# A change to a kernel

A Trainium2 kernel in raw Bass. Each change is traced through the code before it is run; then its result is given, and at the end why.

## The inputs

From the reference program:

~~~python
D_MODEL = 1024
BATCH = 1
SEQ = 256
DEPTH = 1
N_FOX_HEADS = 8
FOX_HEAD_DIM = 64
FOX_WIDTH = N_FOX_HEADS * FOX_HEAD_DIM
N_DIFF_HEADS = 4
DIFF_QK_DIM = 64
DIFF_V_DIM = 2 * DIFF_QK_DIM
DIFF_QK_WIDTH = N_DIFF_HEADS * 2 * DIFF_QK_DIM
DIFF_WIDTH = N_DIFF_HEADS * DIFF_V_DIM
MIX_WIDTH = FOX_WIDTH + DIFF_WIDTH
IN_SIZES = (FOX_WIDTH, FOX_WIDTH, FOX_WIDTH, N_FOX_HEADS,
            DIFF_QK_WIDTH, DIFF_QK_WIDTH, DIFF_WIDTH)
IN_WIDTH = sum(IN_SIZES)
IN_SPLITS = tuple(int(v) for v in np.cumsum(IN_SIZES)[:-1])
ROPE_THETA = 500000.0
ROPE_DIM = DIFF_QK_DIM // 4
D_FF = 2816
FFN_RESIDUAL_WEIGHT = 0.5
Q_BLOCK = 128
RMS_EPS = 1e-6
HG_HEADS = 8
HG_DK = 128
HG_DV = 128
HG_WIDTH = HG_HEADS * HG_DK
HG_CHUNK = 64
AT_HEADS = 8
AT_DH = 128
AT_WIDTH = AT_HEADS * AT_DH
MOBA_BLOCK = 256
MOBA_TOPK = 3
Q_CHUNK = 16
REL_BUCKETS = 32
REL_MAX_DIST = 128
D_FF_2 = -(-8 * D_MODEL // (3 * 256)) * 256
N_BRANCH = 2
NORM_EPS = 1e-6
IN_COLS = sum(IN_SIZES_2)
def setup_inputs(seed=0):
    out = dict(first_inputs(seed))
    for name, value in second_inputs(seed + 1).items():
        if name != "x":
            out[name + "_2"] = value
    return out
def setup_inputs(seed=0):
    import zlib
    import numpy as np
    out = dict(_drawn_inputs(seed))
    spreads = {}
    factors = {'ffn1_post_g': 3.858,
     'mix_post_g': 3.547,
     'fox_forget_b': 8.0,
     'diff_lambda_q1': 8.0,
     'diff_subln_g': 4.626,
     'ffn2_pre_g': 5.476,
     'ffn2_post_g': 7.928,
     'attn_norm_g_2': 5.625,
     'hg_out_norm_g_2': 8.0,
     'q_norm_g_2': 8.0,
     'k_norm_g_2': 8.0,
     'rel_bias_table_2': 5.003,
     'ffn_norm_g_2': 5.363}
    for name, (base, spread) in spreads.items():
        noise = np.random.default_rng([zlib.crc32(name.encode()), seed]).standard_normal(out[name].shape)
        drawn = base * np.exp(spread * noise) if base else spread * noise
        out[name] = __import__('jax').numpy.asarray(drawn.astype(out[name].dtype))
    for name, factor in factors.items():
        out[name] = (out[name] * factor).astype(out[name].dtype)
    return out
~~~

## The kernel

This version passes the check below. Parts that the changes do not touch are left out, as marked.

~~~python
from contextlib import ExitStack
import numpy as np
import concourse.bass as bass
from concourse import mybir
F32 = mybir.dt.float32
F32R = mybir.dt.float32r
BF16 = mybir.dt.bfloat16
U8 = mybir.dt.uint8
ALU = mybir.AluOpType
ACT = mybir.ActivationFunctionType
AX = mybir.AxisListType.X
P = 128
S = 256
TT = S // P
# ... lines 15 to 20 left out
RING = 3
PIECE = 2048
# ... lines 23 to 41 left out
N_WIN2 = N_FFN2 + FFN_PIECES
N_WHG = N_WIN2 + 36
N_WAT = N_WHG + 4
N_WOUT2 = N_WAT + 4
N_FFN3 = N_WOUT2 + 4
N_END = N_FFN3 + FFN_PIECES
T_FFN1, T_WIN, T_WOUT, T_FFN2, T_WIN2, T_WHG, T_WAT, T_WOUT2, T_FFN3 = range(9)
TURN_AFTER = {T_WOUT: N_WOUT, T_WAT: N_WHG, T_WOUT2: N_WAT}
BY_TILE, BY_HALF = [(0, 0), (0, 1), (1, 0), (1, 1)], [(0, 0), (1, 0), (0, 1), (1, 1)]
DIFF_FIRST = [(0, 1), (1, 1), (0, 0), (1, 0)]
FILLS = [DIFF_FIRST if u == T_WOUT else BY_HALF if u in (T_FFN1, T_WOUT2) else BY_TILE for u in range(9)]
C_ID, C_TRI, C_ONES, C_MASK, C_COS, C_SIN = 0, 128, 256, 384, 512, 528
C_END = 544
HG_FIRST, HG_LEAD, MOBA_FIRST = 24, 2, 56
MOBA_Q_SQUARES = [44, 46]
WIN_GROUPS = [1, 0]
DIFF_FROM, DIFF_LEAD, DIFF_BEHIND = 12, (4, 2), (5, 2, 2)
FOX_LEAD = (3, 3)
FOX_BEHIND = {4: (1, 2), 5: (2, 1), 6: (1, 1), 7: (0, 0)}
BY_B, BY_J = [(0, 0), (0, 1), (1, 0), (1, 1)], [(0, 0), (1, 0), (0, 1), (1, 1)]
RADIX = [1, 4, 16]
N_RADIX = len(RADIX)
QX, QY, QZ, QN = 0, 96, 160, 192
HG_BANK_USES = TT * (1 + 2 * N_RADIX)
R_LAM, R_FB, R_END = 0, 256, 264
G_TURN, G_QG, G_KG, G_GAM, G_END = 0, 72, 73, 74, 90
def constants():
    c = np.zeros((P, C_END), np.float32)
    row, col = np.arange(P)[:, None], np.arange(P)[None, :]
    c[:, C_ID:C_ID + P] = row == col
    c[:, C_TRI:C_TRI + P] = row <= col
    c[:, C_ONES:C_ONES + P] = 1.0
    c[:, C_MASK:C_MASK + P] = np.where(col > row, MASKED, 0.0)
    inv = np.float32(ROPE_THETA) ** (-np.arange(0, 16, 2, dtype=np.float32) / np.float32(16))
    ang = np.arange(S, dtype=np.float32)[:, None] * inv[None, :].astype(np.float32)
    for t in range(TT):
        c[:, C_COS + 8 * t:C_COS + 8 * t + 8] = np.cos(ang[t * P:(t + 1) * P])
        c[:, C_SIN + 8 * t:C_SIN + 8 * t + 8] = np.sin(ang[t * P:(t + 1) * P])
    lv = np.zeros((P, N_RADIX, QN), np.float32)
    for r, m in enumerate(RADIX):
        for i, (at, n) in enumerate(((QX, 3 * m), (QY, 2 * m), (QZ, m))):
            of_block = (np.arange(n * P // (4 * m)) // n)[None, :]
            lv[:, r, at:at + of_block.size] = (row // (4 * m) == of_block) & (row // m % 4 == i)
# ... lines 85 to 94 left out
def build(nc, x_d, wg_d, wu_d, wd_d, win_d, wout_d, win2_d, whg_d, wat_d, wout2_d,
          fixed_d, rows_d, post_d, rel_d, level_d, hot_d, out_d, row_d, skew_d):
    with ExitStack() as ctx:
        def sb(name, shape, dt=F32):
            return ctx.enter_context(nc.sbuf_tensor(name, shape, dt))
        def sem(name):
            return ctx.enter_context(nc.semaphore(name))
        level = sb("level", [P, N_RADIX, QN], U8)
# ... lines 103 to 151 left out
        tp = ctx.enter_context(nc.psum_tensor("tp", [P, 2, BLK], F32))
# ... lines 153 to 163 left out
        x_in = [sem(f"x_in{i}") for i in range(2 * TT)]
        part_in = [sem(f"part_in{i}") for i in range(4)]
        part_hi, part_lo, warm_ready, fixed_in = sem("part_hi"), sem("part_lo"), sem("warm_ready"), sem("fixed_in")
        head_in, bias_parts_in, tail_in = sem("head_in"), sem("bias_parts_in"), sem("tail_in")
        raw_in = [sem(f"raw_in{s}") for s in range(RING)]
        hi_ready, lo_ready, piece_used = sem("hi_ready"), sem("lo_ready"), sem("piece_used")
        row_product, row_copied, row_padded = sem("row_product"), sem("row_copied"), sem("row_padded")
        row_out, rows_spread, bias_in, post_in = sem("row_out"), sem("rows_spread"), sem("bias_in"), sem("post_in")
        dve_setup, act_setup = sem("dve_setup"), sem("act_setup")
        src_ready, turn_full, turn_scaled = sem("src_ready"), sem("turn_full"), sem("turn_scaled")
        act_hi_ready, act_lo_ready = sem("act_hi_ready"), sem("act_lo_ready")
        row_sums, head_squares, head_sums = sem("row_sums"), sem("head_squares"), sem("head_sums")
        rstd_ready, pool_step, dve_step = sem("rstd_ready"), sem("pool_step"), sem("dve_step")
        post_gained = sem("post_gained")
        sil_ready, h_ready, hT_full = sem("sil_ready"), sem("h_ready"), sem("hT_full")
        hT_hi_ready, hT_lo_ready = sem("hT_hi_ready"), sem("hT_lo_ready")
        block_full, gate_sum, up_sum = sem("block_full"), sem("gate_sum"), sem("up_sum")
        gate_scaled, sil_scaled, rstd_turned, rstd_row = (
            sem("gate_scaled"), sem("sil_scaled"), sem("rstd_turned"), sem("rstd_row"))
        acc_bank, gu_first, x_half, post_mean = sem("acc_bank"), sem("gu_first"), sem("x_half"), sem("post_mean")
        evac_a, evac_d = sem("evac_a"), sem("evac_d")
        gate_rows, gate_copied = sem("gate_rows"), sem("gate_copied")
        gate_product, gate_abs, gate_log = sem("gate_product"), sem("gate_abs"), sem("gate_log")
        log_f_ready, decay_sum, aug_ready, padded = (
            sem("log_f_ready"), sem("decay_sum"), sem("aug_ready"), sem("padded"))
        lb_in, lb_exp, lam_in, lam_exp = sem("lb_in"), sem("lb_exp"), sem("lam_in"), sem("lam_exp")
        roped, moba_normed = sem("roped"), sem("moba_normed")
        qkT_full, qT_ready, kT_ready = sem("qkT_full"), sem("qT_ready"), sem("kT_ready")
        scores_done, logits_ready = sem("scores_done"), sem("logits_ready")
        max_found, nmax_ready, exp_done = sem("max_found"), sem("nmax_ready"), sem("exp_done")
        rden_ready, lam_scaled, other_scaled = sem("rden_ready"), sem("lam_scaled"), sem("other_scaled")
        pT_full, pT_a, pT_d, pv_done, o_out = sem("pT_full"), sem("pT_a"), sem("pT_d"), sem("pv_done"), sem("o_out")
# ... lines 196 to 202 stand in the diff
        EXTRA = {}
        for f in (N_FFN1, N_FFN2, N_FFN3):
            EXTRA[f + FFN_PIECES - 1] = 0
        for n in (N_WIN, N_FFN2, N_WIN2, N_FFN3):
            EXTRA[n], EXTRA[n + 1] = 1, 2
        extra_hi = [proj_rounded[:, 0, TOEP:TOEP + PIECE], proj_rounded[:, 0, 4128:4128 + PIECE],
                    proj_rounded[:, 1, 4128:4128 + PIECE]]
        extra_lo = [proj_rounded[:, 1, TOEP:TOEP + PIECE], proj_rounded[:, 0, 4128 + PIECE:4128 + 2 * PIECE],
                    proj_rounded[:, 1, 4128 + PIECE:4128 + 2 * PIECE]]
        def split_weights(k):
            if k in EXTRA:
                return extra_hi[EXTRA[k]], extra_lo[EXTRA[k]]
            return whi[:, k % RING, :], wlo[:, k % RING, :]
        def slot_former(k):
# ... lines 217 to 224 left out
        def pair(p):
            return (1, 0, 2)[p // 4], p % 4
        def score_banks(p):
            return tp if p in (4, 6) else gu
        def late(p):
            return score_banks(p)[:, 0, :]
        def early(p):
            return score_banks(p)[:, 1, 0:S]
        def o_place(p, h, t):
            if pair(p)[0] == 0:
                return score_banks(p)[:, 1, S + (2 * h + t) * 64:S + (2 * h + t + 1) * 64]
            return gu[:, 0, (2 * h + t) * P:(2 * h + t + 1) * P]
        def wout_banks(b):
            return (acc[:, 0, :, :], tp)[b]
# ... lines 239 to 245 stand in the diff
                out.append(list(range(q, q + n)))
                q += n
            if p % 4 == 3:
                out[2] = []
            return out
        def halves(quarters):
            return [q // 2 for q in quarters if q % 2]
        def logits(p):
            return dec_sb[:, :, :] if p % 2 else tmp[:, :, 0:3 * P]
        def win_place(b, t):
            if b < 3:
                return proj[:, t, DQ + b * BLK:DQ + (b + 1) * BLK]
            if b < 5:
                return heads(proj[:, t, (b - 3) * 8 * AUG:(b - 2) * 8 * AUG], 8)[:, :, 0:64]
            return proj[:, t, FV:FV + BLK]
        def fill_bank(u, i):
            if u == T_WOUT:
# ... lines 263 to 275 left out
        POST = 58
        norms = []
        for name in ("pre0", "post0", "pre1", "diff", "post1", "pre2", "post2", "pre3", "moba_q", "moba_k", "hg",
# ... lines 279 to 281 left out
            elif name in ("moba_q", "moba_k"):
# ... lines 283 to 306 left out
        def block_decay(r, t):
            if r == 0:
                return xs[:, t, :]
            at = 512 * t + (None, 0, 384, 480)[r]
            return post[:, at:at + (D >> 2 * r)]
        def to_block_end(r, t):
            if r == 0:
                return tmp[:, t, :]
            at = 512 * t + (None, 256, 448)[r]
            return post[:, at:at + (D >> 2 * r + 1)]
        def hg_queries(t):
            return proj[:, t, G0:G0 + 8 * QN].rearrange("p (h n) -> p h n", h=8)
        def product_n(r, t, hh):
            return TT + 4 * r + 2 * t + hh + 1
# ... lines 321 to 323 left out
        def _(sp):
# ... lines 325 to 329 left out
            def gate_up(f, k, r, c, j):
                dst = raw[:, k % RING, :].rearrange("p (k n) -> p k n", k=4)
                load(k, r, [(dst[:, :, w * FC:(w + 1) * FC],
                             m.rearrange("(k p) n -> p k n", p=P)[:, 4 * j:4 * j + 4, bass.ds(c * FC, FC)])
                            for w, m in enumerate((wg_d[f], wu_d[f]))])
# ... lines 335 to 342 left out
            def x_part(t, h):
                sp.dma_start(x[:, t, h * BLK:(h + 1) * BLK], x_d[t * P:(t + 1) * P, h * BLK:(h + 1) * BLK])\
                  .then_inc(x_in[2 * t + h], 16)
            def half_piece(j, a):
                dst = raw[:, j, :].rearrange("p (k n) -> p k n", k=4)
                for w, m in enumerate((wg_d[0], wu_d[0])):
# ... lines 349 to 351 left out
            def first_pieces():
                x_part(0, 0)
                half_piece(0, 0)
                x_part(1, 0)
                half_piece(0, 1)
                x_part(0, 1)
                half_piece(1, 0)
                x_part(1, 1)
# ... lines 360 to 385 left out
            def two_blocks(w, n0, order):
                for n, (b, j) in enumerate(order):
# ... lines 388 to 400 left out
            for n, group in enumerate(WIN_GROUPS):
# ... lines 402 to 421 left out
        def _(pe):
            def three(out, hi, lo, w_hi, w_lo, start, stop, after_first=None):
                pe.matmul(out, hi, w_hi, start=start, stop=False)
                if after_first is not None:
                    after_first()
                pe.matmul(out, hi, w_lo, start=False, stop=False)
                return pe.matmul(out, lo, w_hi, start=False, stop=stop)
            def half(k, r, banks, j, t, u=None, tiles=range(4), first_j=0, after_first=None):
# ... lines 430 to 432 left out
                for a in tiles:
                    hi, lo = (place[:, a, :] for place in turned_place(u, t, j))
                    mm = three(banks[:, t, :], hi, lo,
# ... lines 436 to 460 left out
            def fills(u, src, *which):
                for i in which:
                    fill(u, i, src)
# ... lines 464 to 473 left out
            def first_block():
# ... lines 475 to 479 left out
                def product(j, t, a):
                    w_hi, w_lo = (w.rearrange("p (k n) -> p k n", k=4)[:, a, :] for w in split_weights(j))
                    hi, lo = (place[:, a, :] for place in turned_place(u, t, j))
                    return three(gu[:, t, :], hi, lo, w_hi, w_lo, start=j == 0 and a == 0, stop=j == 1 and a == 3)
# ... lines 484 to 532 left out
            def ffn(f, n0, u_next):
# ... lines 534 to 571 left out
                def last_down(k, t):
# ... lines 573 to 575 left out
                    for b in range(2):
                        for a in range(2):
# ... lines 578 to 581 left out
                            if t and u_next is not None and b == 0:
# ... lines 583 to 619 left out
            def turn_qk(p):
                kind, i = pair(p)
                for n in range(2):
                    for h in range(1 if kind == 1 else 2):
                        for t in range(TT):
                            if kind == 0:
                                src = proj[:, t, ((FQ, FK)[n] + (2 * i + h) * AUG):((FQ, FK)[n] + (2 * i + h + 1) * AUG)]
                            else:
                                col = (DQ, DK)[n] + i * P if kind == 1 else (AQ, AK)[n] + i * S + h * P
                                src = proj[:, t, col:col + P]
                            mm = pe.transpose(turned[0:src.shape[1], n, h * S + t * P:h * S + (t + 1) * P], src, idn)
                mm.then_inc(qkT_full, 1)
            def scores(p):
                kind = pair(p)[0]
                pe.wait_ge(qT_ready, p + 1)
# ... lines 635 to 642 stand in the diff
                for h in range(2):
                    q = (qd_sb if kind == 1 else q_sb)[0:rows_used, h, :]
                    k = k_sb[0:rows_used, 0 if kind == 1 else h, :]
                    lt, el = late(p)[:, h * S:(h + 1) * S], early(p)[:, h * P:(h + 1) * P]
                    mm = pe.matmul(lt, q[:, P:S], k, start=True, stop=kind == 2)
                    if kind < 2:
                        mm = pe.matmul(lt[:, P:S], id16[:, :], mask16[:, :], start=False, stop=True)
                    mm = pe.matmul(el, q[:, 0:P], k[:, 0:P], start=True, stop=kind == 2)
                    if kind < 2:
                        mm = pe.matmul(el, id16[:, :], mask16[:, :], start=False, stop=True)
                mm.then_inc(scores_done, 1)
            def turn_weights(p):
                pe.wait_ge(exp_done, p + 1)
                for h in range(2):
                    for n in range(3):
                        mm = pe.transpose(turned[:, h, n * P:(n + 1) * P], e_sb[:, h, n * P:(n + 1) * P], idn)
                mm.then_inc(pT_full, 1)
            def values(p):
                kind, i = pair(p)
                if p >= 2:
                    pe.wait_ge(o_out, p - 1)
# ... lines 664 to 675 left out
            def diff_and_fox():
                left = [(h, a) for h in range(DIFF_FROM, 24) for a in range(4)]
                def behind(n):
                    for _ in range(n):
                        h, a = left.pop(0)
                        block_half(N_WIN, 0, h, tiles=[a])
                units = [(t, a) for t in range(TT) for a in range(4)]
                def products(n):
                    for _ in range(n):
                        t, a = units.pop(0)
                        filled(T_WOUT, t + 1)
                        half(N_WOUT, 0, wout_banks(0), 1, t, tiles=[a], first_j=1)
                behind(DIFF_LEAD[0])
# ... lines 689 to 692 left out
                behind(DIFF_LEAD[1])
                for p in range(4):
                    scores(p)
                    behind(DIFF_BEHIND[0])
                    turn_weights(p)
                    behind(DIFF_BEHIND[1])
# ... lines 699 to 704 left out
                    behind(DIFF_BEHIND[2])
                scores(4)
                turn_qk(5)
                behind(FOX_LEAD[0])
                pe.wait_ge(src_ready, TT)
                fills(T_WOUT, from_proj(MIX), 0, 1)
                behind(FOX_LEAD[1])
                for p in range(4, 8):
# ... lines 713 to 718 left out
                    products(FOX_BEHIND[p][0])
                    if p == 7:
                        pe.wait_ge(o_out, 7)
# ... lines 722 to 726 left out
                    products(FOX_BEHIND[p][1])
# ... lines 728 to 731 left out
            def hg_turn(t):
# ... lines 733 to 735 left out
                for n, col in enumerate((HF, HQ)):
# ... lines 737 to 740 left out
            def hg_diagonal(t):
# ... lines 742 to 746 left out
                mm.then_inc(hg_prod, 1)
            def hg_four(r, t, hh):
                if hh == 0:
                    pe.wait_ge(hg_built, TT * r + t + 1)
                    pe.wait_ge(hg_spread, TT * r + t + 1)
                    pe.wait_ge(hg_k, TT * r + t + 1)
                pe.wait_ge(hg_copied, product_n(r, t, hh) - 2)
# ... lines 754 to 757 left out
                mm.then_inc(hg_prod, 1)
            def hg_wide_level(t):
                pe.wait_ge(hg_q, TT * N_RADIX + t + 1)
                pe.wait_ge(hg_k, TT * N_RADIX + t + 1)
# ... lines 762 to 765 left out
                mm.then_inc(hg_prod, 1)
            def hg_across():
                pe.wait_ge(hg_q, TT * (N_RADIX + 1) + 1)
                pe.wait_ge(hg_k, TT * (N_RADIX + 1) + 1)
                pe.wait_ge(hg_wide, 1)
# ... lines 771 to 773 left out
                mm.then_inc(hg_prod, 1)
            def hg_values(t):
                pe.wait_ge(hg_copied, HG_BANK_USES)
                pe.wait_ge(hg_wide, t + 1)
# ... lines 778 to 828 left out
            pe.wait_ge(o_out, 8)
            fills(T_WOUT, from_proj(MIX), 2, 3)
            half(N_WOUT + 1, 0, wout_banks(1), 1, 1, first_j=1)
            filled(T_WOUT, 3)
            for b in range(2):
                half(N_WOUT + 2 + b, 0, wout_banks(b), 0, 0, first_j=1).then_inc(acc_bank, 1)
            filled(T_WOUT, 4)
# ... lines 836 to 861 left out
            for r in range(N_RADIX):
# ... lines 863 to 884 left out
            for t in range(TT):
                pe.wait_ge(src_ready, TT + t + 1)
                fills(T_WHG, from_proj(HQ), 2 * t, 2 * t + 1)
# ... lines 888 to 896 left out
            for j in range(2):
                for t in range(TT):
                    half(N_WHG + 2 + j, 0, acc[:, :, 1, :], j, t, T_WHG)
                    if (j, t) == (0, 1):
                        pe.wait_ge(o_out, 12)
                        fills(T_WAT, from_proj(AQ), 0, 1)
                    elif (j, t) == (1, 0):
                        fills(T_WAT, from_proj(AQ), 2, 3)
# ... lines 905 to 910 left out
            for j in range(2):
                for t in range(TT):
                    if j and not t:
                        pe.wait_ge(src_ready, 2 * TT + 1)
                        fills(T_WOUT2, from_proj(HI), 0, 1)
# ... lines 916 to 918 left out
            for b in range(2):
                for t in range(TT):
                    half(N_WOUT2 + b, 0, acc[:, :, b, :], 0, t, T_WOUT2)
                    if b == 0 and t == 1:
                        pe.wait_ge(src_ready, 2 * TT + 2)
                        fills(T_WOUT2, from_proj(HI), 2, 3)
# ... lines 925 to 936 left out
        def _(act):
            def hi(k, r=0):
                act.wait_ge(raw_in[k % RING], landed(k, r))
                if isinstance(r, int) and k >= RING and k not in EXTRA:
                    act.wait_ge(piece_used, slot_former(k) + 1 + 3 * r)
                elif k >= RING and k not in EXTRA:
                    act.wait_ge(piece_used, k - RING + 1 + 3 * r)
                act.activation(split_weights(k)[0], raw[:, k % RING, :], ACT.Copy).then_inc(hi_ready, 1)
            def fills(u, *which):
                if u in TURN_AFTER:
                    act.wait_ge(piece_used, TURN_AFTER[u])
                for i in which:
                    f = turn_n(u) + i
                    act.wait_ge(turn_scaled, f + 1)
                    act.activation(turned_place(u, *FILLS[u][i])[0], heads(tmp[:, f % 2, :], 4), ACT.Copy)\
                       .then_inc(act_hi_ready, 1)
# ... lines 953 to 961 left out
            def acc_sums(m, t, b):
                await_bank(act, m, t, b)
                act.wait_ge(row_sums, row_n(f"post{m}", t, b) - 1)
                at = POST + 2 * t + b
                act.activation(junk[:, b * BLK:(b + 1) * BLK], total(m, t, b), ACT.Square,
                               accum_out=sums[:, at:at + 1]).then_inc(row_sums, 1)
            def norms_between(m, u, n1):
                if u in (T_WIN, T_WIN2):
                    hi(n1 + 2)
# ... lines 971 to 973 left out
                fills(u, 0)
                if m < 3:
                    acc_sums(m, 1, 0)
                fills(u, 1)
# ... lines 978 to 980 left out
                if u in (T_FFN2, T_FFN3):
                    hi(n1 + 2)
                fills(u, 2)
                if u in (T_FFN2, T_FFN3):
                    load_table(3 if u == T_FFN2 else 4, ACT.Silu)
                fills(u, 3)
                x_sums(m + 1, 1)
            def ffn(f, n0, n1):
# ... lines 989 to 1010 left out
                hi(n0 + 3)
                hi(n0 + 4)
# ... lines 1013 to 1018 left out
                hi(n0 + 5)
                silu(1, 0)
                silu(1, 1)
                hi(n0 + 6)
                act.wait_ge(piece_used, n0 + 5)
                hidden(1, 0)
                hidden(1, 1)
                hi(n0 + 7)
                with act.Fori(2, NC - 1) as c:
                    silu(c, 0)
                    hi(n0 + 8, c - 2)
                    silu(c, 1)
                    hi(n0 + 9, c - 2)
                    hidden(c, 0)
                    hidden(c, 1)
                    hi(n0 + 10, c - 2)
                last = n0 + 3 * NC - 1
                hi(last)
# ... lines 1037 to 1045 stand in the diff
                act.wait_ge(piece_used, used)
                src = block_banks(g)[:, 0, :]
                act.activation(dst, heads(src, 8) if len(dst.shape) == 3 else src, ACT.Copy, scale=rstd[:, 0:1])\
                   .then_inc(evac_a, 1)
            def block_out(n0, g0, h):
                j = h // 2
                if h % 2 and j % 2:
                    b = j // 2
                    evac(g0 + b, n0 + j + 1, win_place(b, 0) if g0 == 0 else proj[:, 0, b * BLK:(b + 1) * BLK])
            def next_hi(n0, g0, h):
                if h % 2:
                    hi(n0 + h // 2 + RING)
            def after(n0, g0, h):
                block_out(n0, g0, h)
                next_hi(n0, g0, h)
# ... lines 1061 to 1084 left out
            def weights_out(p):
                act.wait_ge(pT_full, p + 1)
                if p:
                    act.wait_ge(pv_done, p)
                act.activation(pT_sb[:, 0, :], turned[:, 0, 0:3 * P], ACT.Copy).then_inc(pT_a, 1)
            def diff_and_fox():
                def squares(i):
                    act.wait_ge(o_out, i + 1)
                    for t in range(TT):
                        src = proj[:, t, MIX + BLK + i * P:MIX + BLK + (i + 1) * P]
                        n = 2 * i + t
                        ins = act.activation(junk[:, n * P:(n + 1) * P], src, ACT.Square, accum_out=sums[:, 2 + n:3 + n])
                    ins.then_inc(head_sums, 1)
# ... lines 1098 to 1103 left out
                weights_out(0)
# ... lines 1105 to 1107 left out
                weights_out(1)
# ... lines 1109 to 1113 left out
                weights_out(2)
# ... lines 1115 to 1120 left out
                weights_out(3)
# ... lines 1122 to 1126 left out
                fills(T_WOUT, 0)
                block_out(N_WIN, 0, 23)
                fills(T_WOUT, 1)
                for p in range(4, 8):
                    weights_out(p)
# ... lines 1132 to 1137 left out
            def attention_between(p0, n0, g0, h0):
# ... lines 1139 to 1141 left out
                for p in range(p0, p0 + 4):
# ... lines 1143 to 1147 left out
                    weights_out(p)
# ... lines 1149 to 1177 left out
            fills(T_FFN1, 0)
            for a in range(1, 4):
                first_hi(0, a, 1)
            fills(T_FFN1, 1)
            first_hi(1, 0, 2)
            fills(T_FFN1, 2)
            x_sums(0, 0)
            first_hi(1, 2, 2)
            fills(T_FFN1, 3)
            hi(2)
# ... lines 1188 to 1207 left out
            hi(N_WOUT + 3)
            fills(T_WOUT, 2, 3)
            hi(N_FFN2)
            hi(N_FFN2 + 1)
# ... lines 1212 to 1215 left out
            with act.Fori(0, 2) as i:
                for b in range(3):
                    hi(N_WIN2 + 3 + 2 * b, 2 * i)
                    evac(6 + b, N_WIN2 + 2 + 2 * b + 6 * i, proj[:, 0, bass.ds(b * BLK + i * (3 * BLK), BLK)])
                    hi(N_WIN2 + 4 + 2 * b, 2 * i)
# ... lines 1221 to 1232 left out
            h = HG_FIRST + 8
            def along(h):
                after(N_WIN2, 6, h)
                if h in MOBA_Q_SQUARES:
                    t = MOBA_Q_SQUARES.index(h)
                    act.wait_ge(hg_k, 2 * TT)
                    act.wait_ge(hg_q, 2 * TT)
                    act.wait_ge(hg_tot, TT)
                    act.wait_ge(evac_a, 16)
                    act.wait_ge(evac_d, 16)
                    act.activation(xs[:, t, :], proj[:, t, AQ:AQ + D], ACT.Square).then_inc(head_squares, 1)
            def spread(r, t):
                act.wait_ge(hg_q, TT * r + t + 1)
                if r:
# ... lines 1247 to 1256 stand in the diff
                h += 1
                spread(0, t)
            for r in range(N_RADIX):
                for t in range(TT):
                    for hh in range(2):
                        along(h)
                        h += 1
                    if r < N_RADIX - 1:
                        spread(r + 1, t)
                    if r == 0:
                        along(h)
                        h += 1
            n = HG_BANK_USES + TT
            for t in range(TT):
                act.wait_ge(hg_prod, HG_BANK_USES + t + 1)
                act.activation(attnT[0:64, 2 * t, :, 64:P], heads(acc[0:64, t, 0, :], 8), ACT.Copy).then_inc(hg_wide, 1)
                along(h)
# ... lines 1274 to 1276 left out
            act.wait_ge(hg_prod, n + 1)
# ... lines 1278 to 1298 left out
            fills(T_WHG, 0, 1)
            fills(T_WHG, 2, 3)
# ... lines 1301 to 1305 left out
            hi(N_WHG + 3)
            hi(N_WAT)
            fills(T_WAT, 0, 1, 2, 3)
            for k in range(4):
                hi(N_WAT + 1 + k)
            fills(T_WOUT2, 0, 1)
            hi(N_WOUT2 + 1)
            hi(N_WOUT2 + 2)
            fills(T_WOUT2, 2, 3)
            hi(N_WOUT2 + 3)
            act.wait_ge(src_ready, 2 * TT + 2)
            hi(N_FFN3)
            hi(N_FFN3 + 1)
# ... lines 1319 to 1321 left out
        def _(pool):
            steps = [0]
            def link(ins):
                steps[0] += 1
                ins.then_inc(pool_step, 1)
# ... lines 1327 to 1364 left out
            pool.dma_start(post[:, 0:N_RADIX * QN], level_d).then_inc(tail_in, 16)
# ... lines 1366 to 1387 left out
            for t in range(TT):
                pool.wait_ge(hg_f, t + 1)
                for r in range(N_RADIX):
# ... lines 1391 to 1395 left out
                    ins = pool.tensor_tensor(whole, f[:, :, 0:1], end[:, :, 0:1], ALU.mult)
                    if r < N_RADIX - 1:
                        link(ins)
                ins.then_inc(hg_tot, 1)
            norm("moba_q")
            norm("moba_k")
            for t in range(TT):
                v = heads(proj[:, t, AK:AK + D], 8)
                ins = pool.tensor_tensor(v, v, per(rstd[:, 42 + 8 * t:50 + 8 * t], P), ALU.mult)
            ins.then_inc(moba_normed, 1)
# ... lines 1406 to 1415 left out
        def _(dve):
            steps = [0]
            def link(ins):
                steps[0] += 1
                ins.then_inc(dve_step, 1)
# ... lines 1421 to 1425 left out
            def half_lo(k, b):
                dve.wait_ge(hi_ready, k + 1)
                w_hi, w_lo = (w[:, b * PIECE // 2:(b + 1) * PIECE // 2] for w in split_weights(k))
                ins = dve.tensor_tensor(w_lo, raw[:, k % RING, b * PIECE // 2:(b + 1) * PIECE // 2], w_hi.bitcast(F32),
                                        ALU.subtract)
                if b:
                    ins.then_inc(lo_ready, 1)
            def fill_scaled(u, i):
# ... lines 1434 to 1437 left out
                at = G_TURN + 8 * u + 4 * FILLS[u][i][1]
                dve.tensor_tensor(heads(tmp[:, f % 2, :], 4), heads(fill_bank(u, i), 4),
                                  per(cols[:, at:at + 4], P), ALU.mult).then_inc(turn_scaled, 1)
            def fill_rest(u, i):
                f = turn_n(u) + i
                dve.wait_ge(act_hi_ready, f + 1)
                hi, rest = turned_place(u, *FILLS[u][i])
                dve.tensor_tensor(rest, heads(tmp[:, f % 2, :], 4), hi.bitcast(F32), ALU.subtract)\
                   .then_inc(act_lo_ready, 1)
            def fills(u, *which):
                for first in which[::2]:
                    for i in (first, first + 1):
                        fill_scaled(u, i)
                    for i in (first, first + 1):
                        fill_rest(u, i)
# ... lines 1453 to 1465 left out
            def mean(m, t):
                at = POST + 2 * t
                dve.wait_ge(row_sums, row_n(f"post{m}", t, 1))
                dve.scalar_tensor_tensor(out=post_ms[:, t:t + 1], in0=sums[:, at:at + 1], scalar=EPS * D,
                                         in1=sums[:, at + 1:at + 2], op0=ALU.add, op1=ALU.add).then_inc(post_mean, 1)
# ... lines 1471 to 1482 left out
            def norms_between(m, u, n1):
                if m == 3:
                    residual(m, 0, 0)
                    residual(m, 0, 1)
                    lo(n1 + 1)
                else:
                    lo(n1 + 1)
# ... lines 1490 to 1502 left out
                lo(n1 + 2)
            def ffn(f, n0, n1):
# ... lines 1505 to 1560 left out
                if n1 is not None:
                    lo(n1)
# ... lines 1563 to 1584 left out
            def k_out(p):
# ... lines 1586 to 1589 left out
                elif kind == 0:
# ... lines 1591 to 1594 left out
            def late_maxima(p):
                dve.wait_ge(scores_done, p + 1)
                n = 4 * (p % 2)
                dve.tensor_reduce(mx[:, n:n + 2], heads(late(p), 2), AX, ALU.max)
# ... lines 1599 to 1621 left out
            def weights_out(p):
                dve.wait_ge(exp_done, p + 1)
                n = 6 * (p % 2)
                dve.reciprocal(rden[:, n:n + 4], den[:, :]).then_inc(rden_ready, 1)
                dve.wait_ge(rden_ready, p + 1)
                if pair(p)[0] == 1:
                    dve.tensor_scalar(rden[:, n + 4:n + 6], rden[:, n + 1:n + 4:2], lam[:, 5:6], None, ALU.mult)\
                       .then_inc(lam_scaled, 1)
                dve.wait_ge(pT_full, p + 1)
                if p:
                    dve.wait_ge(pv_done, p)
                dve.tensor_copy(pT_sb[:, 1, :], turned[:, 1, 0:3 * P]).then_inc(pT_d, 1)
            def output(p):
# ... lines 1635 to 1638 left out
                if kind == 1:
                    dve.wait_ge(lam_scaled, i + 1)
                    for t in range(TT):
                        r = n + 4 + (0 if t else 1)
                        ins = dve.tensor_scalar(tmp[:, 0, t * P:(t + 1) * P], o[1][t], rden[:, r:r + 1], None, ALU.mult)
                    ins.then_inc(other_scaled, 1)
                    dve.wait_ge(other_scaled, i + 1)
                for t in range(TT):
                    for h in range(1 if kind == 1 else 2):
                        r = rden[:, n + (0 if t else 2) + h:n + (0 if t else 2) + h + 1]
                        col = (MIX + i * P + 64 * h, MIX + BLK + i * P, AQ + i * S + h * P)[kind]
                        if kind == 1:
                            ins = dve.scalar_tensor_tensor(out=proj[:, t, col:col + P], in0=o[0][t], scalar=r,
                                                           in1=tmp[:, 0, t * P:(t + 1) * P], op0=ALU.mult, op1=ALU.subtract)
                        else:
                            wid = 64 if kind == 0 else P
                            ins = dve.tensor_scalar(proj[:, t, col:col + wid], o[h][t], r, None, ALU.mult)
                ins.then_inc(o_out, 1)
            def diff_and_fox():
                def normed(i):
                    dve.wait_ge(rstd_ready, norm_n("diff", i))
                    for t in range(TT):
                        d = proj[:, t, MIX + BLK + i * P:MIX + BLK + (i + 1) * P]
                        ins = dve.tensor_scalar(d, d, rstd[:, 2 + 2 * i + t:3 + 2 * i + t], None, ALU.mult)
                        if i == 3:
                            ins.then_inc(src_ready, 1)
# ... lines 1665 to 1668 left out
                weights_out(0)
# ... lines 1670 to 1674 left out
                weights_out(1)
# ... lines 1676 to 1680 left out
                weights_out(2)
                k_out(3)
                output(2)
                block_out(N_WIN, 0, 19)
                maxima(3)
                next_lo(N_WIN, 0, 17)
                normed(1)
                weights_out(3)
                normed(2)
                k_out(4)
                output(3)
                maxima(4)
                k_out(5)
                normed(3)
                next_lo(N_WIN, 0, 19)
                fill_scaled(T_WOUT, 0)
# ... lines 1697 to 1713 stand in the diff
                        maxima(p + 1, late_found=True)
                    output(p)
                    if p < 7:
                        half_lo(N_WOUT + 2, p - 5)
            def attention_between(p0, n0, g0, h0, also=lambda p: None):
                block_out(n0, g0, h0 - 1)
                k_out(p0)
                put_off = [h0 - 1]
                for p in range(p0, p0 + 4):
                    here = [[h for h in halves(q) if h % 2] for q in laid(p, 2 * h0)]
                    maxima(p)
                    for h in put_off:
                        next_lo(n0, g0, h)
                    if p > p0:
# ... lines 1728 to 1730 left out
                    put_off = here[0] + here[1]
                    weights_out(p)
# ... lines 1733 to 1737 left out
                    if p < p0 + 3 and put_off:
                        next_lo(n0, g0, put_off.pop(0))
                    for h in here[2]:
                        block_out(n0, g0, h)
                        put_off.append(h)
                also(p0 + 3)
                return put_off
# ... lines 1745 to 1753 left out
            def first_setup():
# ... lines 1755 to 1758 left out
                dve.tensor_copy(level[:, :, :].rearrange("p l n -> p (l n)"), post[:, 0:N_RADIX * QN])
# ... lines 1760 to 1762 left out
                g = cols[:, G_TURN + 8 * T_WOUT + 4:G_TURN + 8 * T_WOUT + 8]
# ... lines 1764 to 1794 left out
            for n in range(2):
                q1, k1 = (rows[:, R_LAM + (2 * n + a) * 64:R_LAM + (2 * n + a + 1) * 64] for a in range(2))
                ins = dve.tensor_tensor_reduce(tmp[:, 0, n * 64:(n + 1) * 64], q1, k1, 1.0, 0.0, ALU.mult, ALU.add,
                                               lam[:, n:n + 1])
            ins.then_inc(lam_in, 1)
            dve.wait_ge(gate_product, 1)
            for t in range(TT):
                ins = dve.scalar_tensor_tensor(out=lf[:, 1, t, :], in0=tp[:, 0, 16 * t + 8:16 * t + 16],
                                               scalar=rstd[:, t:t + 1], in1=rows[:, R_FB:R_FB + 8], op0=ALU.mult, op1=ALU.add)
            link(ins)
            for t in range(TT):
                ins = dve.scalar_tensor_tensor(out=lf[:, 0, t, :], in0=tp[:, 0, 16 * t:16 * t + 8],
                                               scalar=rstd[:, t:t + 1], in1=lf[:, 1, t, :], op0=ALU.mult, op1=ALU.add)
            link(ins)
# ... lines 1809 to 1816 left out
            link(dve.tensor_tensor(lam[:, 4:5], lam[:, 2:3], lam[:, 3:4], ALU.subtract))
            dve.tensor_scalar(lam[:, 5:6], lam[:, 4:5], LAM_INIT, None, ALU.add)
            dve.wait_ge(gate_log, 2)
            dve.scalar_tensor_tensor(out=lf[:, 4, :, :], in0=lf[:, 0, :, :], scalar=0.0, in1=lf[:, 3, :, :],
                                     op0=ALU.min, op1=ALU.subtract).then_inc(log_f_ready, 1)
            dve.memset(qd_sb, 0.0).then_inc(padded, 1)
            for h in range(4, 11):
                after(N_WIN, 0, h)
                if h == 9:
                    dve.wait_ge(decay_sum, 1)
                    dve.wait_ge(evac_a, 2)
                    c = tp[:, 1, 0:16].rearrange("p (t h) -> p t h", t=TT)
                    q2, k2 = (proj[:, :, a:a + 8 * AUG].rearrange("p t (h n) -> p t h n", h=8) for a in (FQ, FK))
                    dve.tensor_scalar(q2[:, :, :, 64], c, 8.0, None, ALU.mult)
                    dve.tensor_scalar(k2[:, :, :, 65], c, -1.0, None, ALU.mult)
# ... lines 1832 to 1839 stand in the diff
            norms_between(2, T_WIN2, N_WIN2)
            dve.wait_ge(rstd_ready, norm_n("pre3", 1))
            with dve.Fori(0, 2) as i:
                for b in range(3):
                    lo(N_WIN2 + 3 + 2 * b, 2 * i)
                    evac(6 + b, N_WIN2 + 2 + 2 * b + 6 * i, proj[:, 1, bass.ds(b * BLK + i * (3 * BLK), BLK)])
                    lo(N_WIN2 + 4 + 2 * b, 2 * i)
            for t in range(TT):
                dve.wait_ge(hg_sig, t + 1)
                f, k = heads(xs[:, t, :], 8), heads(proj[:, t, HF:HF + D], 8)
                link(dve.tensor_tensor(f, f, per(lb[:, 7, :], P), ALU.mult))
                dve.tensor_tensor(f, f, per(lb[:, 6, :], P), ALU.add).then_inc(hg_f, 1)
                dve.tensor_tensor(k, k, per(lb[:, 7, :], P), ALU.mult).then_inc(hg_k, 1)
                dve.wait_ge(hg_f, t + 1)
                after(N_WIN2, 6, HG_FIRST + 1 + 4 * t)
                if t == 0:
                    after(N_WIN2, 6, HG_FIRST + 3)
            after(N_WIN2, 6, HG_FIRST + 7)
            h = HG_FIRST + 8
            def of_q(r, t, at, n):
                return hg_queries(t)[:, :, at:at + n * P // 4].rearrange("p h (b n) -> p h b n", n=n * RADIX[r])
# ... lines 1861 to 1877 stand in the diff
                dve.wait_ge(hg_built, TT * r + t + 1)
                q = in_blocks(proj[:, t, HQ:HQ + D], m)
                dve.tensor_tensor(q[:, :, :, m:4 * m], of_q(r, t, QX, 3), decays(r, t, 0, 3 * m), ALU.mult).then_inc(hg_q, 1)
            def decay_keys(r, t):
                m = RADIX[r]
                dve.wait_ge(hg_tot, t + 1)
                dve.wait_ge(hg_prod, product_n(r, t, 1))
                dve.wait_ge(hg_k, TT * r + t + 1)
                k = proj[:, t, HF:HF + D].rearrange("p (b four m) -> p b four m", four=4, m=m)
                end = to_block_end(r, t).rearrange("p (b two) -> p b two", two=2)
                f = block_decay(r, t).rearrange("p (b four) -> p b four", four=4)
                dve.tensor_tensor(k[:, :, 0:2, :], k[:, :, 0:2, :],
                                  end.rearrange("p b (two o) -> p b two o", o=1).to_broadcast([P, D // (4 * m), 2, m]), ALU.mult)
                dve.tensor_tensor(k[:, :, 2, :], k[:, :, 2, :], f[:, :, 3:4].to_broadcast([P, D // (4 * m), m]), ALU.mult)                   .then_inc(hg_k, 1)
            def decay_across():
                last = HG_BANK_USES
                dve.wait_ge(hg_prod, last + 1)
                dve.wait_ge(hg_k, TT * (N_RADIX + 1))
                k = proj[:, 0, HF:HF + D].rearrange("p (h two m) -> p h two m", two=2, m=64)[:, :, 0, :]
                of_tile = [block_decay(N_RADIX, t).rearrange("p (h two) -> p h two", two=2) for t in range(TT)]
                dve.tensor_tensor(k, k, of_tile[0][:, :, 1:2].to_broadcast([P, 8, 64]), ALU.mult).then_inc(hg_k, 1)
                dve.wait_ge(hg_prod, last + 2)
                dve.wait_ge(hg_q, TT * (N_RADIX + 1))
                q = proj[:, 1, HQ:HQ + D].rearrange("p (h two m) -> p h two m", two=2, m=64)[:, :, 1, :]
                dve.tensor_tensor(q, q, of_tile[1][:, :, 0:1].to_broadcast([P, 8, 64]), ALU.mult).then_inc(hg_q, 1)
            def keep_diagonal(t):
                dve.wait_ge(hg_prod, t + 1)
                dve.tensor_tensor(attnT[:, 2 * t, :, :], heads(acc[:, t, :, :].rearrange("p b n -> p (b n)"), 8),
                                  idn.rearrange("p (o n) -> p o n", o=1).to_broadcast([P, 8, P]), ALU.mult)                   .then_inc(hg_copied, 1)
            def keep_four(r, t, hh):
                m = RADIX[r]
                dve.wait_ge(hg_prod, product_n(r, t, hh))
                found = acc[:, hh, :, :].rearrange("p b (two n) -> p (b two) n", two=2)
                to = attnT[:, 2 * t, 4 * hh:4 * hh + 4, :].rearrange("p h n -> p (h n)").rearrange("p (b n) -> p b n", n=4 * m)
                for i, at in enumerate((QX, QY, QZ)):
                    wide = (3 - i) * P // 4
                    ins = dve.copy_predicated(to[:, :, (i + 1) * m:4 * m],
                                              level[:, r:r + 1, at:at + wide].to_broadcast([P, 4, wide]),
                                              found[:, :, at:at + wide])
                    if i < 2:
                        link(ins)
                ins.then_inc(hg_copied, 1)
            def square_sums(name, t):
                dve.wait_ge(head_squares, head_n(name, t) - head_n("diff", 3))
                at = {"moba_q": 26, "moba_k": 42, "hg": 10}[name] + 8 * t
                dve.tensor_reduce(sums[:, at:at + 8], heads(xs[:, t, :], 8), AX, ALU.add).then_inc(head_sums, 1)
            def along(h):
                after(N_WIN2, 6, h)
                if h in MOBA_Q_SQUARES:
                    square_sums("moba_q", MOBA_Q_SQUARES.index(h))
            for t in range(TT):
                dve.wait_ge(hg_prod, t + 1)
# ... lines 1930 to 1952 stand in the diff
                along(h)
                h += 1
            for t in range(TT):
                square_sums("moba_k", t)
            after(N_WIN2, 6, h)
            for t in range(TT):
                dve.wait_ge(rstd_ready, norm_n("moba_q", t))
                v = heads(proj[:, t, AQ:AQ + D], 8)
                ins = dve.tensor_tensor(v, v, per(rstd[:, 26 + 8 * t:34 + 8 * t], P), ALU.mult)
                if t:
                    ins.then_inc(moba_normed, 1)
                square_sums("hg", t)
                after(N_WIN2, 6, h + 1 + t)
            for t in range(TT):
# ... lines 1967 to 1982 left out
            fills(T_WHG, 0, 1)
            for h in left:
                next_lo(N_WIN2, 6, h)
            fills(T_WHG, 2, 3)
# ... lines 1987 to 2003 left out
            fills(T_WAT, 0, 1, 2, 3)
# ... lines 2005 to 2009 left out
            fills(T_WOUT2, 0, 1)
# ... lines 2011 to 2013 left out
            fills(T_WOUT2, 2, 3)
# ... lines 2015 to 2022 left out
def kernel(**inputs):
# ... lines 2024 to 2043 left out
    for f, names in enumerate((("ffn1_w_gate", "ffn1_w_up", "ffn1_w_down"),
# ... lines 2045 to 2071 left out
~~~

## The check

Each version is built for the chip and then run in the instruction-level simulator with its race detector on. The run must end, and the outputs must be finite and agree with the reference within bounds. A version can fail by a data race, a semaphore race, a deadlock, NaN or inf, wrong values, a read of memory that it has not written, or a refusal by the build. The simulator fills memory that was never written with NaN and refuses most reads of bytes that still belong to an earlier tile. The race detector takes semaphore waits and drains, with what follows from them, as order. Queue order serves between TensorE's matmuls and transposes, except in the row-tile case below; on another engine it does not order a compute instruction's write after an earlier compute instruction's read, whatever the distance. It also counts as data races, when nothing orders them, two engines on one PSUM bank and 32-partition quadrant, reads included; two matmuls from different row tiles of one tiling mode into one bank and quadrant; and two Pool instructions in which different Q7 cores both read or both write the same 16 partitions, the cores being counted from each operand's start partition. A wait on an engine's compute instruction covers its earlier compute instructions. Most reads of SBUF or PSUM bytes last written under another tensor's name are refused, padding included.

## Change 1, to the kernel above

~~~diff
--- before.py
+++ after.py
@@ -196,7 +196,8 @@
         hg_sig, hg_turned, hg_f, hg_q0 = sem("hg_sig"), sem("hg_turned"), sem("hg_f"), sem("hg_q0")
         hg_q, hg_k, hg_tot, hg_prod, hg_copied = (
             sem("hg_q"), sem("hg_k"), sem("hg_tot"), sem("hg_prod"), sem("hg_copied"))
-        hg_y, hg_built, hg_spread, hg_wide = sem("hg_y"), sem("hg_built"), sem("hg_spread"), sem("hg_wide")
+        hg_y, hg_y0, hg_built, hg_spread, hg_wide = (
+            sem("hg_y"), sem("hg_y0"), sem("hg_built"), sem("hg_spread"), sem("hg_wide"))
         hg_cross, hg_o, hg_gate, hg_out = sem("hg_cross"), sem("hg_o"), sem("hg_gate"), sem("hg_out")
         merge_gates, merged = sem("merge_gates"), sem("merged")
         out_in = sem("out_in")
@@ -239,7 +240,7 @@
         def total(m, t, b):
             return wout_banks(b)[:, t, :] if m == 1 else acc[:, t, b, :]
         def laid(p, q0):
-            behind = (3, 2, 2)
+            behind = (4, 1, 2)
             q = q0 + 2 + sum(behind) * (p % 4)
             out = []
             for n in behind:
@@ -635,8 +636,8 @@
                 pe.wait_ge(kT_ready, p + 1)
                 if p in (1, 2, 3, 9, 10, 11):
                     pe.wait_ge(o_out, p)
-                elif p in (5, 6, 7):
-                    pe.wait_ge(o_out, p - 1)
+                elif p == 5:
+                    pe.wait_ge(o_out, 4)
                 if p == 5:
                     pe.wait_ge(turn_scaled, turn_n(T_WOUT) + 2)
                 rows_used = AUG if kind == 0 else P
@@ -1037,9 +1038,10 @@
                 edge_silu(last - 2, NC - 1, 0)
                 if n1 is not None:
                     hi(n1)
-                    hi(n1 + 1)
                 edge_silu(last - 2, NC - 1, 1)
                 for t in range(TT):
+                    if t and n1 is not None:
+                        hi(n1 + 1)
                     act.wait_ge(hT_full, 3 * f + 2 + t)
                     act.activation(last_hT(act_hi, t), heads(gu[:, t, 0:S], 2), ACT.Copy).then_inc(hT_hi_ready, 1)
             def evac(g, used, dst):
@@ -1247,10 +1249,12 @@
                     act.wait_ge(hg_prod, product_n(r - 1, t, 1))
                 m = RADIX[r]
                 q = in_blocks(proj[:, t, HQ:HQ + D], m)
-                for i, at in enumerate((QX, QY, QZ)):
+                for i, at in ((1, QY), (0, QX), (2, QZ)):
                     n = (3 - i) * m
                     place = hg_queries(t)[:, :, at:at + n * P // (4 * m)].rearrange("p h (b n) -> p h b n", n=n)
                     ins = act.activation(place[:, :, :, 0:m], q[:, :, :, (i + 1) * m:(i + 2) * m], ACT.Copy)
+                    if i == 1:
+                        ins.then_inc(hg_y0, 1)
                 ins.then_inc(hg_spread, 1)
             for t in range(TT):
                 along(h)
@@ -1697,17 +1701,19 @@
                 fill_scaled(T_WOUT, 1)
                 block_out(N_WIN, 0, 23)
                 fill_rest(T_WOUT, 0)
+                weights_out(4)
                 late_maxima(5)
-                weights_out(4)
                 k_out(6)
                 maxima(5, late_found=True)
                 fill_rest(T_WOUT, 1)
                 output(4)
                 next_lo(N_WIN, 0, 21)
                 for p in range(5, 8):
-                    if p < 7:
-                        late_maxima(p + 1)
+                    if p == 6:
+                        late_maxima(7)
                     weights_out(p)
+                    if p == 5:
+                        late_maxima(6)
                     if p < 6:
                         k_out(p + 2)
                     if p < 7:
@@ -1832,8 +1838,8 @@
                     dve.memset(q2[:, :, :, 65], 8.0)
                     dve.memset(k2[:, :, :, 64], 1.0).then_inc(aug_ready, 1)
             diff_and_fox()
+            fills(T_WOUT, 2, 3)
             lo(N_WOUT + 3)
-            fills(T_WOUT, 2, 3)
             lo(N_FFN2)
             norms_between(1, T_FFN2, N_FFN2)
             ffn(1, N_FFN2, N_WIN2)
@@ -1861,17 +1867,21 @@
             def decays(r, t, i, n):
                 f = block_decay(r, t).rearrange("p (h b four) -> p h b four", h=8, four=4)
                 return f[:, :, :, i:i + 1].to_broadcast([P, 8, P // (4 * RADIX[r]), n])
-            def build_queries(r, t):
+            def build_second(r, t):
                 m = RADIX[r]
                 dve.wait_ge(hg_q, TT * r + t + 1)
                 if r:
+                    dve.wait_ge(hg_prod, product_n(r - 1, t, 1))
                     dve.wait_ge(hg_tot, t + 1)
                 q = in_blocks(proj[:, t, HQ:HQ + D], m)
-                x_part, y_part = of_q(r, t, QX, 3), of_q(r, t, QY, 2)
-                dve.tensor_tensor(y_part[:, :, :, m:2 * m], q[:, :, :, 3 * m:4 * m], decays(r, t, 2, m), ALU.mult)                   .then_inc(hg_y, 1)
-                dve.tensor_tensor(x_part[:, :, :, m:2 * m], q[:, :, :, 2 * m:3 * m], decays(r, t, 1, m), ALU.mult)
+                dve.tensor_tensor(of_q(r, t, QY, 2)[:, :, :, m:2 * m], q[:, :, :, 3 * m:4 * m], decays(r, t, 2, m), ALU.mult)\
+                   .then_inc(hg_y, 1)
+            def build_first(r, t):
+                m = RADIX[r]
                 dve.wait_ge(hg_y, TT * r + t + 1)
-                dve.tensor_tensor(x_part[:, :, :, 2 * m:3 * m], y_part[:, :, :, m:2 * m], decays(r, t, 1, m), ALU.mult)                   .then_inc(hg_built, 1)
+                dve.wait_ge(hg_y0, TT * r + t + 1)
+                dve.tensor_tensor(of_q(r, t, QX, 3)[:, :, :, m:3 * m], of_q(r, t, QY, 2), decays(r, t, 1, 2 * m), ALU.mult)\
+                   .then_inc(hg_built, 1)
             def decay_queries(r, t):
                 m = RADIX[r]
                 dve.wait_ge(hg_spread, TT * r + t + 1)
@@ -1930,23 +1940,29 @@
                 dve.wait_ge(hg_q0, TT)
                 q = proj[:, t, HQ:HQ + D]
                 dve.tensor_tensor(q, q, xs[:, t, :], ALU.mult).then_inc(hg_q, 1)
+                build_second(0, t)
                 keep_diagonal(t)
-                build_queries(0, t)
+                build_first(0, t)
                 along(h)
                 h += 1
+            put_off = []
             for r in range(N_RADIX):
                 for t in range(TT):
                     for hh in range(2):
                         keep_four(r, t, hh)
+                        if put_off:
+                            along(put_off.pop())
                         if hh:
                             decay_queries(r, t)
+                            if r < N_RADIX - 1:
+                                build_second(r + 1, t)
                             decay_keys(r, t)
                             if r < N_RADIX - 1:
-                                build_queries(r + 1, t)
+                                build_first(r + 1, t)
                         along(h)
                         h += 1
                     if r == 0:
-                        along(h)
+                        put_off.append(h)
                         h += 1
             decay_across()
             for t in range(TT):
~~~

### Trace

1. Hunks, in order.
   - Semaphores: `hg_y0` is added.
   - `laid`: `behind` goes from (3,2,2) to (4,1,2).
   - `scores` (TensorE): p = 6 and 7 lose `wait_ge(o_out, p - 1)`; p = 5 keeps `o_out` >= 4. PSUM `tp`, `gu`.
   - ScalarE `ffn` tail: `hi(n1 + 1)` moves between the two `last_hT` copies. `hi_ready`, `hT_hi_ready`.
   - ScalarE `spread`: the copy order becomes QY, QX, QZ, and the QY copy raises `hg_y0`.
   - VectorE `diff_and_fox`: `weights_out(4)` moves before `late_maxima(5)`; `late_maxima(6)` moves after `weights_out(5)`.
   - VectorE: `fills(T_WOUT, 2, 3)` moves before `lo(N_WOUT + 3)`.
   - VectorE: `build_queries` splits into `build_second` and `build_first`; one wider multiply replaces two.
   - VectorE HG loop: `build_second` runs earlier, and one `along(h)` is put off through `put_off`.

2. `laid`. The sum stays 7, so `q = q0 + 2 + 7 * (p % 4)` starts at the same quarter. At p % 4 == 3 the third list is emptied; the first two still hold 4 + 1 = 5 quarters, as 3 + 2 did. No quarter is dropped or repeated. VectorE uses `laid` in `attention_between`; its other callers are left out. The count closes.

3. `scores`, banks. `score_banks(p)` is `tp` for p in (4, 6), else `gu`. `pair(4)` is kind 0, so `o_place(4, h, t)` is `tp[:, 1, S + ...]`, which `output(4)` reads on VectorE through `o[h][t]`. `scores(6)` writes `late(6)` = `tp[:, 0, :]` and `early(6)` = `tp[:, 1, 0:S]`. `BLK` columns fill one bank, so bank 1 of `tp` is written by TensorE and read by VectorE in the same quadrants. The columns differ, but the Trainium skill's PSUM page says disjoint columns of one bank and quadrant still collide. Likewise `o_place(5)` lies in `gu[:, 1, S + ...]` and `scores(7)` writes `gu[:, 1, 0:S]`.

4. Does another wait put `scores(6)` after `output(4)`? `output(4)` raises `o_out` to 5. The removed wait for p = 6 was exactly `o_out` >= 5, and for p = 7 exactly `o_out` >= 6. The remaining waits in `scores(6)` are `qT_ready` >= 7 and `kT_ready` >= 7.
   - VectorE's new order is `weights_out(4)`, `late_maxima(5)`, `k_out(6)`, `maxima(5)`, `fill_rest(T_WOUT, 1)`, `output(4)`. `k_out(6)` comes before `output(4)`, so `kT_ready` = 7 says nothing of it.
   - `products` waits through `filled(T_WOUT, t + 1)`, met at the latest by `fill_rest(T_WOUT, 1)`, also before `output(4)`.
   - `values(5)` waits for `o_out` >= 4, which is only `output(3)`.
   - `exp_done` >= 6, in `turn_weights(5)`, rests on the p = 5 maxima, again before `output(4)`.

5. Could `scores(6)` stand late enough on TensorE to follow `pT_d` = 6, which VectorE raises in `weights_out(5)` after `output(4)`? TensorE's order in `diff_and_fox` is not altered by the diff. In the passing version VectorE ran `late_maxima(6)`, waiting on `scores_done` >= 7, before `weights_out(5)`, which raises `pT_d`. Had `scores(6)` waited behind anything needing `pT_d` = 6, that version would have deadlocked. So `scores(6)` does not depend on `weights_out(5)`, and the next event after `output(4)` on VectorE cannot be its cover.

6. The same for `scores(7)`. VectorE at p = 5 runs `weights_out(5)`, `late_maxima(6)`, `k_out(7)`, then maxima for 6, then `output(5)`. `kT_ready` = 8 comes before `output(5)`. `late_maxima(7)` still precedes `weights_out(6)`, so `scores(7)` cannot depend on `pT_d` = 7. The printed `pe.wait_ge(o_out, 7)` is at p == 7, after `scores(7)` must have been issued. `values(6)` waits for `o_out` >= 5 only. Nothing printed orders `scores(7)` after `output(5)`.
   TensorE lines 713-718, 722-726 and 728-731 and ScalarE's query copies are left out; an explicit `o_out` wait there would close steps 4 and 6. None is printed.

7. `diff_and_fox` on VectorE, deadlock? `weights_out(4)` needs `exp_done` >= 5, `pT_full` >= 5 and `pv_done` >= 4, none of which needs `late_maxima(5)`. Then `late_maxima(5)` needs `scores_done` >= 6, whose `o_out` >= 4 came from `output(3)` and whose `turn_scaled` came from `fill_scaled(T_WOUT, 1)`, both earlier. `late_maxima(6)` after `weights_out(5)` still precedes the p = 6 maxima completion. No cycle.

8. ScalarE `hi(n1 + 1)`. The conversions stay in order n1, n1 + 1, then n1 + 2 from `norms_between`. For n1 in `EXTRA` both targets lie in `proj_rounded`. The load slot of n1 + 1 held piece n1 - 2, whose `hi` is earlier. `hT_hi_ready` for t = 0 no longer waits behind it. No cycle shows.

9. `fills(T_WOUT, 2, 3)` on VectorE needs the TensorE turns made after `o_out` >= 8, which `output(7)` has given. TensorE needs `lo(N_WOUT + 3)` only at `half(N_WOUT + 2 + b, ...)` with b = 1, after `filled(T_WOUT, 3)`. The new order serves that.

10. HG arithmetic. ScalarE's QY copy is `q[:, :, :, 2m:3m]` into Y[0:m]; `build_second` puts q[3m:4m] times decay 2 into Y[m:2m]. `build_first` writes X[m:3m] = Y[0:2m] times decay 1, giving q[2m:3m]·d1 and q[3m:4m]·d2·d1, the two old products. The widths, 2m on each side, agree.

11. HG order. `build_first` waits for `hg_y` and for `hg_y0` >= TT·r + t + 1; `hg_y0` is raised once per `spread(r, t)`. Writes of Y at r >= 1 must follow the level r - 1 matmuls; `build_second` adds `hg_prod` >= `product_n(r - 1, t, 1)`. At r = 1, t = 0 that is 2 + 0 + 0 + 1 + 1 = 4, which `keep_four(0, 0, 1)` has already met. X is written after `hg_y`, behind the same wait. `decay_queries` rewrites q after `hg_spread`, which covers ScalarE's reads. This closes.

12. `put_off`. At r = 0, t = 0 the third h is held until after `keep_four(0, 1, 0)`; at t = 1 until after `keep_four(1, 0, 0)`. It runs before the next `along(h)`, so h stays ascending and the list ends empty. Whether TensorE needs that `along` before the awaited product is in lines 863-884, left out; no fault is shown.

13. Weighing. The HG split and the moved conversions close on their waits. The dropped `o_out` waits leave `scores(6)` writing `tp` bank 1 beside the reads in `output(4)`, and `scores(7)` writing `gu` bank 1 beside those in `output(5)`. Every printed path to `scores(6)` stops before `output(4)`. The forecast is a PSUM bank race between TensorE and VectorE, met first at `scores(6)`; the left-out TensorE lines are the remaining doubt.

Verdict before the run: it fails with a data race (chance of passing: 30 in 100).

### Result

The version failed with a data race.

~~~text
PsumBankConflict: PSUM bank conflict (core 0): DVE READ(tp) and the earlier PE WRITE(tp) both use PSUM bank 7, partitions 0-31, and nothing orders them: the earlier instruction is PE instruction #1473 and engine DVE is only synchronized with PE instructions through #1459.
Prior Instruction I-1480 :  PE Matmult out=[dt.float32@tp_set+640:[[1024, 128], [1, 128]]] in=[dt.bfloat16@mask16_set:[[128, 128], [1, 128]], dt.bfloat16@id16_set:[[128, 128], [1, 128]]] start_tensor_calc=False stop_tensor_calc=True tile_size=(128, 128) tile_position=(0, 0)  update:S[scores_done]++1
Current Instruction I-5795 : DVE TensorScalarPtr wait:S[pv_done]>=5 out=[dt.float32@proj_set+3104:[[18432, 128], [1, 64]]] in=[dt.float32@tp_set+768:[[1024, 128], [1, 64]], dt.float32@rden_set+2:[[12, 128], [1, 1]]] op0=AluOpType.mult reverse0=False op1=AluOpType.bypass reverse1=False apply_transpose=False is_tensor_scalar_addr=False is_scalar_tensor_tensor=False is_tensor_tensor_scan=False negate_second_output=False 
~~~

## Trying a fix

Steps 3, 4 and 6 found it. PE #1473, at `tp` + 640, is the `early(6)` mask matmul; `output(4)` reads `tp` + 768, with DVE synchronized only through #1459. TensorE needs `o_out` >= 5 before `scores(6)` and, for the same slip in `gu`, 6 before `scores(7)`.

~~~diff
--- before.py
+++ after.py
@@ -637,6 +637,6 @@
                 if p in (1, 2, 3, 9, 10, 11):
                     pe.wait_ge(o_out, p)
-                elif p == 5:
-                    pe.wait_ge(o_out, 4)
+                elif p in (5, 6, 7):
+                    pe.wait_ge(o_out, p - 1)
                 if p == 5:
                     pe.wait_ge(turn_scaled, turn_n(T_WOUT) + 2)
~~~

`scores(6)` and `scores(7)` again follow `output(4)` and `output(5)`, so the bank reads are over first. VectorE reaches those outputs before `late_maxima(6)` and `late_maxima(7)`, and TensorE kept its order in `diff_and_fox`, so no cycle is expected. The remaining doubt is the later code, not yet reached: the split query builds and the put-off `along(h)`, whose TensorE partners are left out. A pass is more likely than not. Chance of passing: 80 in 100.

The patched version passed the check.

The run confirms that with both waits back no race is left in this check, though the patched version was not run on a chip. The patch cures the fault and gives up the change's earlier start of both score products, the `late(p)` part included, which writes bank 0 while the reads in `output` stay in bank 1. No run tested the p = 7 wait alone.

## Why change 1 failed

The deciding rule is in the Trainium skill's PSUM page and in the check: two engines on one bank and quadrant collide even at disjoint columns. Before the change, the dropped wait on `o_out` made TensorE wait for VectorE's reads of that bank. The page records `PSUM_COLLISION` and wrong read data when the accesses overlap in time, so a chip can be harmed too.

The trace in hindsight. Steps 3 and 4 decided it, and they hold: the same `tp` bank, a removed wait equal to `output(4)`, and no other wait behind it. Step 5 has one slip: the next event after `output(4)` on VectorE is `next_lo(N_WIN, 0, 21)`, not `weights_out(5)`, and its deadlock argument does not exclude a TensorE wait on that; the message shows that no such wait ordered `scores(6)`. Steps 4 and 6 depended on left-out TensorE lines, flagged as such; the message settles step 4. Step 6's second race, `scores(7)` against `output(5)` in `gu`, was never reported by a run; the patched version restores `o_out` >= 6 there, so it does not have it. The other printed moves (HG split, `hi(n1 + 1)`, `put_off`) remain in the patched version, so the simulator accepts them; that settles nothing about a chip.

To carry over. When a change drops a wait between two engines that use PSUM, check every access by the other engine, read or write, to the banks and quadrants that the waiting engine touches next, other columns included, and find what else orders the two.
